# A change to a kernel

A Trainium2 kernel in raw Bass. Each change is traced through the code before it is run; then its result is given, and at the end why.

## The inputs

From the reference program:

~~~python
D_MODEL = 1024
BATCH = 1
SEQ = 2048
DEPTH = 1
HEAD_DIM = 64
NSA_HEADS = 8
NSA_KV_GROUPS = 2
NSA_GROUP_SIZE = NSA_HEADS // NSA_KV_GROUPS
CMP_BLOCK = 32
CMP_STRIDE = 16
CMP_HIDDEN = 128
SEL_BLOCK = 64
SEL_TOPK = 8
WINDOW = 512
NSA_Q_BLOCK = 64
FORCED_SCORE = 1e9
DIFF_HEADS = 4
DIFF_Q_BLOCK = 128
MOE_GROUPS = 4
EXPERTS_PER_GROUP = 4
N_EXPERTS = MOE_GROUPS * EXPERTS_PER_GROUP
MOE_TOPK = 2
EXPERT_FF = D_MODEL // 8
RMS_EPS = 1e-6
SUBLN_EPS = 1e-5
NEG_INF = -1e30
N_ALIBI_HEADS = NSA_HEADS + DIFF_HEADS
NSA_Q_COLS = NSA_HEADS * HEAD_DIM
NSA_KV_COLS = NSA_KV_GROUPS * HEAD_DIM
NSA_GATE_COLS = 3 * NSA_HEADS
DIFF_QK_COLS = DIFF_HEADS * 2 * HEAD_DIM
DIFF_V_COLS = DIFF_HEADS * 2 * HEAD_DIM
IN_COLS = NSA_Q_COLS + 6 * NSA_KV_COLS + NSA_GATE_COLS + 2 * DIFF_QK_COLS + DIFF_V_COLS + 2 * D_MODEL
kernel_name = 'hybrid_nsa_diffattn_hier_moe'
_drawn_inputs = setup_inputs
def setup_inputs(seed: int = 0) -> dict:
    key = jax.random.key(seed)
    ks = jax.random.split(key, 24)
    D, L, HD = D_MODEL, DEPTH, HEAD_DIM
    def nrm(k, shape, scale):
        return jax.random.normal(k, shape, jnp.float32) * scale
    def gain(k, shape):
        return 1.0 + 0.02 * jax.random.normal(k, shape, jnp.float32)
    return {
        'x': nrm(ks[0], (BATCH, SEQ, D), 1.0),
        'norm1_g': gain(ks[1], (L, D)),
        'w_in': nrm(ks[2], (L, D, IN_COLS), D ** -0.5),
        'cmp_pe': nrm(ks[3], (L, 2, CMP_BLOCK, HD), 0.02),
        'cmp_w1': nrm(ks[4], (L, 2, CMP_BLOCK * HD, CMP_HIDDEN), (CMP_BLOCK * HD) ** -0.5),
        'cmp_b1': nrm(ks[5], (L, 2, CMP_HIDDEN), 0.02),
        'cmp_w2': nrm(ks[6], (L, 2, CMP_HIDDEN, HD), CMP_HIDDEN ** -0.5),
        'cmp_b2': nrm(ks[7], (L, 2, HD), 0.02),
        'diff_lambda': nrm(ks[8], (L, 4, HD), 0.1),
        'diff_subln_g': gain(ks[9], (L, 2 * HD)),
        'w_branch_a': nrm(ks[10], (L, NSA_HEADS * HD, D), (NSA_HEADS * HD) ** -0.5),
        'w_branch_b': nrm(ks[11], (L, DIFF_HEADS * 2 * HD, D), (DIFF_HEADS * 2 * HD) ** -0.5),
        'w_out': nrm(ks[12], (L, D, D), D ** -0.5),
        'norm2_g': gain(ks[13], (L, D)),
        'router_grp_w': nrm(ks[14], (L, D, MOE_GROUPS), D ** -0.5),
        'router_grp_b': nrm(ks[15], (L, MOE_GROUPS), 0.01),
        'router_exp_w': nrm(ks[16], (L, D, MOE_GROUPS, EXPERTS_PER_GROUP), D ** -0.5),
        'router_exp_b': nrm(ks[17], (L, MOE_GROUPS, EXPERTS_PER_GROUP), 0.01),
        'exp_w_gate': nrm(ks[18], (L, N_EXPERTS, D, EXPERT_FF), D ** -0.5),
        'exp_w_up': nrm(ks[19], (L, N_EXPERTS, D, EXPERT_FF), D ** -0.5),
        'exp_w_down': nrm(ks[20], (L, N_EXPERTS, EXPERT_FF, D), EXPERT_FF ** -0.5),
        'final_norm_g': gain(ks[21], (D,)),
    }
def setup_inputs(seed=0):
    import zlib
    import numpy as np
    out = dict(_drawn_inputs(seed))
    spreads = {}
    factors = {'cmp_pe': 22.096,
     'cmp_b1': 8.0,
     'cmp_b2': 5.906,
     'diff_subln_g': 3.529,
     'router_grp_b': 64.0,
     'router_exp_b': 21.008,
     'final_norm_g': 7.514,
     'norm2_g': 3.836}
    for name, (base, spread) in spreads.items():
        noise = np.random.default_rng([zlib.crc32(name.encode()), seed]).standard_normal(out[name].shape)
        drawn = base * np.exp(spread * noise) if base else spread * noise
        out[name] = __import__('jax').numpy.asarray(drawn.astype(out[name].dtype))
    for name, factor in factors.items():
        out[name] = (out[name] * factor).astype(out[name].dtype)
    return out
~~~

## The kernel

This version passes the check below. Parts that the changes do not touch are left out, as marked.

~~~python
from contextlib import contextmanager
import numpy as np
from concourse.alu_op_type import AluOpType
D = 1024
T = 2048
P = 128
HD = 64
DT = D // P
NT = T // P
NCH = T // 512
NSA_HEADS, GROUPS, PAIRS = 8, 2, 4
DIFF_HEADS = 4
N_ALIBI = NSA_HEADS + DIFF_HEADS
CMP_BLOCK, CMP_STRIDE, CMP_HIDDEN = 32, 16, 128
NCMP = (T - CMP_BLOCK) // CMP_STRIDE + 1
SEL_BLOCK, SEL_TOPK, WINDOW = 64, 8, 512
# ... lines 17 to 23 stand in the diff
LAM_INIT = 0.8 - 0.6 * float(np.exp(-0.3 * 0))
V_SEL, V_WIN, V_GATE, V_DIFF = 0, 128, 256, 280
VCOLS = 280 + 512
# ... lines 27 to 41 left out
def norm_and_v_projection(nc, d, ident, half, xnT, sums, w, w_in, spilled, v_stored):
# ... lines 43 to 47 left out
    HALF, HK, HC, RING = NT // 2, DT // 2, VCOLS // 2, 6
    USED = (0, 2, 1, 5, 4, 6, 7)
    with ExitStack() as ctx:
# ... lines 51 to 56 left out
        stat = ctx.enter_context(nc.sbuf_tensor("p1_stat", [P, 2, 4], fp32))
# ... lines 58 to 64 left out
        x_t = d["x"].rearrange("(n p) d -> n p d", p=P)
# ... lines 66 to 77 left out
        def _(sp):
            def load(m):
                sp.dma_start(xin[:, m % 2, :], x_t[tile(m)]).then_inc(x_in[m % 2], 16)
            def store(q):
                for t, n in ((1, 6), (0, 7)):
                    sp.wait_ge(summed, 7 * q + n)
# ... lines 84 to 120 left out
        def _(pool):
            def root(m):
                pool.wait_ge(var_ready, m + 1)
                nc.gpsimd.tensor_tensor(stat[:, m % 2, 2:3], stat[:, m % 2, 1:2], half[:, 0:1], ALU.pow).then_inc(rstd_ready, 1)
# ... lines 125 to 140 left out
        def _(dve):
            def scale(m):
# ... lines 143 to 147 left out
                nc.vector.tensor_scalar(stat[:, b, 1:2], stat[:, b, 0:1], 1.0 / D, RMS_EPS, ALU.mult, ALU.add).then_inc(var_ready, 1)
                dve.wait_ge(rstd_ready, m + 1)
# ... lines 150 to 171 left out
            def add(q, to, i, other, after=0):
                dve.wait_ge(made, 7 * q + i + 1)
                if after:
                    dve.wait_ge(summed, 7 * q + after)
                nc.vector.tensor_tensor(to, pv[(7 * q + i) % RING][:, 0:HC], other, ALU.add).then_inc(summed, 1)
# ... lines 177 to 214 left out
        def _(pe):
# ... lines 216 to 222 left out
            def product(q, i):
# ... lines 224 to 226 left out
                tokens, weights = ((b11, a11), (b21, a12), (t2, s2), (t1, s1), (t3, s3), (b22, s4), (t4, a22))[i]
# ... lines 228 to 240 left out
                if n >= RING:
# ... lines 242 to 244 left out
                    else:
                        pe.wait_ge(summed, 7 * before + USED[j])
# ... lines 247 to 259 left out
def t_projection(nc, d, xnT, sums, w, w_in, spilled, v_stored):
# ... lines 261 to 265 left out
    HK, HT, QK, QT, UNITS = DT // 2, T // 2, DT // 4, 256, 8
# ... lines 267 to 272 left out
    with ExitStack() as ctx:
        sem = ctx.enter_context(phase_semaphores(nc, [*w_in, *spilled, *v_stored]))
        sb = lambda name, shape: ctx.enter_context(nc.sbuf_tensor("p2_" + name, shape, fp32))
# ... lines 276 to 279 left out
        spare = sb("spare", [P, 2, 512])
        qscale = sb("qscale", [P, PAIRS])
        bank = [[ctx.enter_context(nc.psum_tensor(f"p2_{n}{b}", [P, 512], fp32)) for n in "abc"] for b in range(2)]
# ... lines 283 to 294 left out
        tokens = [xnT[:, 0:HK, 0:HT], sums[1][:], xnT[:, HK:DT, 0:HT], sums[2][:], sums[0][:], xnT[:, HK:DT, HT:T], sums[3][:]]
# ... lines 296 to 323 left out
        def wait_place(eng, n):
# ... lines 325 to 329 left out
            else:
                slot, use = final_block(u, *{0: (0, 0), 1: (1, 1), 3: (1, 0)}[i])
                if use:
                    eng.wait_ge(stored[slot], 16 * use)
        @block.sync
        def _(sp):
# ... lines 336 to 338 left out
            def store(u, half, cols):
# ... lines 340 to 346 left out
                slot = final_block(u, half, cols)[0]
# ... lines 348 to 403 left out
        def _(pe):
# ... lines 405 to 410 left out
            def product(n, k):
                to = bank[n % 2][{1: 0, 6: 0, 7: 0, 4: 0, 5: 1, 3: 1, 2: 2}[k]]
# ... lines 413 to 492 left out
        def _(dve):
# ... lines 494 to 512 left out
            def combine(n):
# ... lines 514 to 525 left out
                if i == 4:
                    slot, use = final_block(u, 0, 1)
# ... lines 528 to 582 left out
def compress(nc, d, s, sem):
# ... lines 584 to 589 left out
    NJ = CMP_BLOCK // 2
    span = CMP_STRIDE * (NCMP - 1) + 1
    with ExitStack() as ctx:
# ... lines 593 to 601 left out
        spread = ctx.enter_context(nc.sbuf_tensor("c_spread", [P, NJ, CMP_HIDDEN], fp32))
# ... lines 603 to 621 left out
        hid_ready = sem("c_hid_ready")
# ... lines 623 to 655 left out
        def _(pe):
# ... lines 657 to 664 left out
            def add_rows(v):
                pe.wait_ge(pe_w1_ready, v + 1)
                if v == 1:
                    pe.wait_ge(bias_ready, 1)
                nc.tensor.matmul(pb[:, v:v + 1], pe_w1[:, v, :], ones[:], start=True, stop=True).then_inc(pb_ready, 1)
# ... lines 670 to 716 left out
def compressed_attention(nc, d, s, sem):
# ... lines 718 to 736 left out
    with ExitStack() as ctx:
        sb = lambda name, shape: ctx.enter_context(nc.sbuf_tensor("a_" + name, shape, fp32))
        prob = [sb(f"prob{k}", [P, GROUPS, 4, P]) for k in range(4)]
        gated = [sb(f"gated{k}", [P, GROUPS, 4, P]) for k in range(2)]
# ... lines 741 to 895 left out
        def _(dve):
            count = [0]
            def link(op):
                count[0] += 1
                op.then_inc(chain, 1)
                dve.wait_ge(chain, count[0])
# ... lines 902 to 917 left out
            def gate(n):
# ... lines 919 to 921 left out
                total, rate, weight = (stat[:, n % 4, k] for k in (2, 3, 4))
# ... lines 923 to 1034 left out
def copiers(flats, segs, cycles, seg_cycle):
# ... lines 1036 to 1038 left out
    row = 0
    for n, (_, _, _, _, nb, _) in enumerate(segs):
# ... lines 1041 to 1043 left out
        if n + 1 == len(segs) or segs[n + 1][0:3] != segs[n][0:3]:
            exping[c + 1] = exping.get(c + 1, 0) + GROUPS * (row * P + 400)
            row = 0
# ... lines 1047 to 1060 left out
def sparse_attention(nc, d, s):
# ... lines 1062 to 1092 left out
    with ExitStack() as ctx:
        sb = lambda name, shape: ctx.enter_context(nc.sbuf_tensor("b_" + name, shape, fp32))
# ... lines 1095 to 1110 left out
        masked, scores_ready, scaled, max_ready, exp_done, inverted, rate_ready, turned, dve_copied, act_copied, \
            used, out_done, half_summed, y_ready = (nc.alloc_semaphore("b_" + n) for n in (
# ... lines 1113 to 1115 left out
        def slot(u, branch, j):
# ... lines 1117 to 1123 left out
        def _(sp):
            def load(k):
                sp.wait_ge(scores_ready, GROUPS * (last_seg[(last_unit[k - 2], "W")] + 1))
                load_queries(sp, d, s, k)
                sp.wait_ge(scaled, GROUPS * (last_seg[(last_unit[k - 2], "S")] + 1))
                load_distances(sp, d, s, k)
# ... lines 1130 to 1191 left out
        def _(pe):
# ... lines 1193 to 1210 left out
            def turn(f):
                u, kind, kb, tiles = flats[f]
# ... lines 1213 to 1231 left out
            def values(f):
                u, kind, kb, tiles = flats[f]
# ... lines 1234 to 1255 left out
        def _(act):
# ... lines 1257 to 1264 left out
            def copy(f):
                u, kind, _, tiles = flats[f]
# ... lines 1267 to 1286 left out
        def _(dve):
            def scale(n, g):
# ... lines 1289 to 1298 left out
                if branch == "S":
                    at = sel_at(u // PAIRS) + k0 * P
                    away = sel[:, j, g, at:at + nb * P]
                    to = slot(u, branch, j)[:, g, k0 * P:(k0 + nb) * P]
                else:
                    at = k0 * P + WINDOW - t * P
                    away = wdist[:, at:at + nb * P]
                    to = slot(u, branch, j)[:, g, 0:nb * P]
# ... lines 1307 to 1320 left out
            def copy(f):
                u, kind, _, tiles = flats[f]
# ... lines 1323 to 1351 left out
def differential_attention(nc, d, s):
# ... lines 1353 to 1389 left out
    with ExitStack() as ctx:
        sb = lambda name, shape: ctx.enter_context(nc.sbuf_tensor("d_" + name, shape, fp32))
# ... lines 1392 to 1408 left out
        bias_ready, scores_ready, scaled, max_ready, exp_done, inverted, ratio_ready, combined, turned, \
            copied, used, out_done, squared, lam_step, lam_exp, rms_step = (nc.alloc_semaphore("d_" + n) for n in (
# ... lines 1411 to 1602 left out
def transpose_branches(nc, d, s):
# ... lines 1604 to 1610 left out
    with ExitStack() as ctx:
# ... lines 1612 to 1614 left out
        var_ready, rstd_ready, normed, b_turned = (nc.alloc_semaphore("t_" + n) for n in ("var_ready", "rstd_ready", "normed", "b_turned"))
# ... lines 1616 to 1636 left out
        def _(pool):
            pool.wait_ge(var_ready, 1)
            nc.gpsimd.tensor_tensor(rstd[:], var[:], s.half[:, 0:1].to_broadcast([P, NT]), ALU.pow).then_inc(rstd_ready, 1)
        @block.vector
        def _(dve):
            def normalize():
                dve.wait_ge(rstd_ready, 1)
# ... lines 1644 to 1646 left out
            nc.vector.tensor_scalar(var[:], s.ssq[:, :, LAST], 1.0 / P, SUBLN_EPS, ALU.mult, ALU.add).then_inc(var_ready, 1)
# ... lines 1648 to 1681 left out
def merge_branches(nc, d, s):
    from concourse import mybir
    from contextlib import ExitStack
    fp32 = mybir.dt.float32
    ALU = mybir.AluOpType
    ACT = mybir.ActivationFunctionType
    NS, OUT_RING, SUMS_FROM = len(MERGE_STEPS), 4, 2 * DT
# ... lines 1689 to 1698 stand in the diff
        def _(sp):
            for n, (c, m) in enumerate(MERGE_STEPS):
                sp.wait_ge(gated, n + 1)
                if n + GATE_RING < NS:
                    load_gates(sp, d, s, n + GATE_RING)
                sp.wait_ge(summed, n + 1)
# ... lines 1705 to 1715 left out
        def _(pe):
            for n, (c, m) in enumerate(MERGE_STEPS):
# ... lines 1718 to 1722 left out
                if n >= 2:
                    pe.wait_ge(gated, n - 1)
# ... lines 1725 to 1727 left out
                mm.then_inc(y_ready, 1)
        @block.scalar
        def _(act):
            for n in range(NS):
                act.wait_ge(s.gates_in[n % GATE_RING], 32 * (n // GATE_RING + 1))
                x = s.gates_T[:, n % GATE_RING]
                nc.scalar.activation(x, x, ACT.Sigmoid).then_inc(sig_ready, 1)
        @block.vector
        def _(dve):
            HK = DT // 2
# ... lines 1738 to 1746 left out
            for n in range(NS):
                dve.wait_ge(y_ready, n + 1)
                dve.wait_ge(sig_ready, n + 1)
                if n >= 2:
                    dve.wait_ge(summed, n - 1)
                for k in range(2):
                    op = nc.vector.tensor_tensor(part[:, n % 2, k, :], s.gates_T[:, n % GATE_RING, k, :], ps[n % 2][k][:], ALU.mult)
                op.then_inc(gated, 1)
                if n >= SUMS_FROM and n - SUMS_FROM < 4:
# ... lines 1756 to 1772 stand in the diff
    fp32 = mybir.dt.float32
    ALU = mybir.AluOpType
    ACT = mybir.ActivationFunctionType
    NR = NG + NG * NE
    NP, HK, RING = NT // 2, DT // 2, 5
    USED = (0, 1, 2, 3, 5, 6, 7)
    RESULTS = ((2, 0, 0), (5, 1, 1), (6, 0, 1), (7, 1, 0))
    with ExitStack() as ctx:
        sem = ctx.enter_context(phase_semaphores(nc))
        sb = lambda name, shape: ctx.enter_context(nc.sbuf_tensor("o_" + name, shape, fp32))
# ... lines 1783 to 1786 left out
        x, h, xg = sb("x", [P, 2, D]), sb("h", [P, 2, D]), sb("xg", [P, 2, D])
# ... lines 1788 to 1795 left out
        h_stored = [sem(f"o_h_stored{b}") for b in range(2)]
        xg_stored = [sem(f"o_xg_stored{b}") for b in range(2)]
        const_in, ss_ready, made, kept_first, summed, added, ss_done, var_ready, rstd_ready, scaled, xg_ready, turned, xgT_ready, \
# ... lines 1799 to 1805 stand in the diff
            return slice(half * 512, (half + 1) * 512)
        def at(b, half):
            return [(t, c) for _, t, c in RESULTS].index((b, half)) + 1
        @block.sync
        def _(sp):
            def load_x(k):
                for b in range(2):
                    sp.dma_start(x[:, b, :], x_t[2 * k + b]).then_inc(x_in[b], 16)
# ... lines 1814 to 1816 left out
            for n, (k, b) in enumerate(tiles):
                sp.wait_ge(added, 4 * k + max(at(b, 0), at(b, 1)))
                sp.dma_start(h_t[n], h[:, b, :]).then_inc(h_stored[b], 16)
                if b == 1:
# ... lines 1821 to 1824 left out
                    for c in range(2):
                        sp.wait_ge(xg_ready, n + c)
                        sp.dma_start(xg_t[n - 1 + c], xg[:, c, :]).then_inc(xg_stored[c], 16)
# ... lines 1828 to 1830 left out
        def token_sums(engine, eng, k):
# ... lines 1832 to 1836 left out
            engine.tensor_tensor(s1, a21, a22, ALU.add).then_inc(ss_ready, 1)
            eng.wait_ge(ss_ready, 4 * k + 1)
            engine.tensor_tensor(s2, s1, a11, ALU.subtract).then_inc(ss_ready, 1)
            engine.tensor_tensor(s3, a11, a21, ALU.subtract).then_inc(ss_ready, 1)
            eng.wait_ge(ss_ready, 4 * k + 3)
            engine.tensor_tensor(s4, a12, s2, ALU.subtract).then_inc(ss_ready, 1)
        @block.gpsimd
        def _(pool):
            def residual(k, m):
                n, b, half = RESULTS[m]
                pool.wait_ge(x_in[b], 16 * (k + 1))
                pool.wait_ge(summed, 7 * k + n)
                y = h[:, b, columns(half)]
                nc.gpsimd.tensor_tensor(y, y, x[:, b, columns(half)], ALU.add).then_inc(added, 1)
            def root(k, b):
                pool.wait_ge(var_ready, 2 * k + b + 1)
                nc.gpsimd.tensor_tensor(stat[:, b, 2:3], stat[:, b, 1:2], s.half[:, 0:1], ALU.pow).then_inc(rstd_ready, 1)
            pool.wait_ge(ss_ready, 4)
# ... lines 1855 to 1863 left out
        def _(pe):
            def product(k, i):
# ... lines 1866 to 1869 left out
                tokens, weights = ((a11, b11), (s2, t2), (a12, b21), (s3, t3), (s1, t1), (s4, b22), (a22, t4))[i]
# ... lines 1871 to 1873 left out
                if i == 1:
                    pe.wait_ge(ss_ready, 4 * k + 4)
                if n == 1:
                    pe.wait_ge(s.ts_ready, 4)
                if n >= RING:
# ... lines 1879 to 1881 left out
                    else:
                        pe.wait_ge(summed, 7 * before + USED[j])
# ... lines 1884 to 1917 left out
        def _(act):
            def squares(k, b):
                act.wait_ge(added, 4 * k + max(at(b, 0), at(b, 1)))
# ... lines 1921 to 1923 left out
            def scale(k, b):
                act.wait_ge(rstd_ready, 2 * k + b + 1)
# ... lines 1926 to 1928 left out
                nc.scalar.activation(xg[:, b, :], h[:, b, :], ACT.Copy, scale=stat[:, b, 2:3]).then_inc(scaled, 1)
            def keep(k):
                act.wait_ge(made, 7 * k + 1)
                if k >= 2:
                    act.wait_ge(summed, 7 * (k - 2) + 2)
# ... lines 1934 to 1953 left out
        def _(dve):
            def sums(k):
                p1, u2, u3, u4 = (kept[:, k % 2, m, :] for m in range(4))
                c11, c12, c21, c22 = (h[:, m // 2, columns(m % 2)] for m in range(4))
                def add(out, i, other, after=0):
                    dve.wait_ge(made, 7 * k + i + 1)
                    if after:
                        dve.wait_ge(summed, 7 * k + after)
                    nc.vector.tensor_tensor(out, ps[(7 * k + i) % RING][:], other, ALU.add).then_inc(summed, 1)
# ... lines 1963 to 1976 left out
            def variance(k, b):
                dve.wait_ge(ss_done, 2 * k + b + 1)
                nc.vector.tensor_scalar(stat[:, b, 1:2], stat[:, b, 0:1], 1.0 / D, RMS_EPS, ALU.mult, ALU.add).then_inc(var_ready, 1)
            def apply_gain(k, b):
                dve.wait_ge(scaled, 2 * k + b + 1)
                nc.vector.tensor_tensor(xg[:, b, :], xg[:, b, :], gain[:], ALU.mult).then_inc(xg_ready, 1)
# ... lines 1983 to 1999 left out
ROUTE_CONST = ("before", "tokens", "steps_of", "lane", "tile_doubles", "tile_numbers")
def load_experts(eng, d, s, g):
    eng.dma_start(s.wgu[g % 2][:], d["w_gu"][g]).then_inc(s.gu_in[g], 16)
def load_down(eng, d, s, g):
    eng.dma_start(s.wd[:, g % 3 * NE * D:(g % 3 + 1) * NE * D], d["w_down"][g]).then_inc(s.d_in[g], 16)
def fetch(nc, pool, d, s, b, tokens, number):
    import concourse.bass as bass
    nc.gpsimd.tensor_copy(s.now[b][:], tokens).then_inc(s.index_ready, 1)
    pool.wait_ge(s.index_ready, number)
    pool.sem_inc(s.fetched, 1)
    nc.gpsimd.indirect_dma_start(s.x[b][:], None, d["xg"], bass.IndirectOffsetOnAxis(ap=s.now[b][:], axis=0)).then_inc(s.gathered[b], 16)
def choose_experts(nc, d, s):
    from concourse import mybir
    from contextlib import ExitStack
    fp32, i32 = mybir.dt.float32, mybir.dt.int32
# ... lines 2015 to 2018 left out
    with ExitStack() as ctx:
        sem = ctx.enter_context(phase_semaphores(nc))
        def sb(name, shape):
            return ctx.enter_context(nc.sbuf_tensor("r_" + name, shape, fp32))
        ones = sb("ones", [P, P])
        constants = [sb(n, [P, k]) for n, k in zip(ROUTE_CONST, (P, NT, NT, P, MAXT + 1, MAXT + 1))]
        before, tokens, steps_of, lane, doubles, numbers = constants
# ... lines 2026 to 2036 left out
        bounds, at_least, at_least_g = sb("bounds", [P, NX]), sb("at_least", [P, MAXT, NX]), sb("at_least_g", [P, MAXT, NG])
        expert, group_of, third, local = (sb(n, [P, MAXT]) for n in ("expert", "group_of", "third", "local"))
        place, masked = sb("place", [P, NT, NX]), sb("masked", [P, NT, NX])
        slot = sb("slot", [P, NT, 2])
# ... lines 2041 to 2047 stand in the diff
        const_in, chain, exp_ready, group_ready, counted, hot_ready, table_ready, index_copied = (
            sem("r_" + n) for n in ("const_in", "chain", "exp_ready", "group_ready", "counted", "hot_ready", "table_ready", "index_copied"))
# ... lines 2050 to 2059 left out
        def _(pool):
            pool.wait_ge(index_copied, 1)
# ... lines 2062 to 2083 left out
        def _(dve):
            count = [0]
            def link(op):
                count[0] += 1
                op.then_inc(chain, 1)
                dve.wait_ge(chain, count[0])
# ... lines 2090 to 2104 left out
            dve.sem_inc(exp_ready, 1)
# ... lines 2106 to 2122 left out
            dve.sem_inc(group_ready, 1)
            link(nc.vector.tensor_tensor(w2[:], v2[:], v1[:], ALU.subtract))
            dve.wait_ge(exp_ready, 2)
            dve.sem_inc(exp_ready, 1)
# ... lines 2127 to 2136 left out
            wide_sum, step = (ahead, other), 1
            while step < NT:
# ... lines 2139 to 2141 left out
                wide_sum, step = (b, a), 2 * step
# ... lines 2143 to 2170 left out
            nc.vector.tensor_tensor(tile_hot[:].rearrange("p t k n -> p (t k) n"), hi.unsqueeze(2).to_broadcast([P, 2 * NT, MAXT]),
                                    numbers[:, 0:MAXT].unsqueeze(1).to_broadcast([P, 2 * NT, MAXT]), ALU.is_equal)
            link(nc.vector.scalar_tensor_tensor(out=lo, in0=hi, scalar=-float(P), in1=slots, op0=ALU.mult, op1=ALU.add))
            for c in range(NCH):
                ts = slice(4 * c, 4 * c + 4)
                hot = tile_hot[:, ts].rearrange("p t k n -> p (t k) n")
                nc.vector.tensor_tensor(lo_hot[:, ts].rearrange("p t k n -> p (t k) n"), lane[:].unsqueeze(1).to_broadcast([P, 8, P]),
                                        lane_of[:, ts].rearrange("p t k -> p (t k)").unsqueeze(2).to_broadcast([P, 8, P]), ALU.is_equal)
                nc.vector.tensor_tensor(put[:, ts, :, 1].rearrange("p t k n -> p (t k) n"), hot,
                                        weight[:, ts].rearrange("p t k -> p (t k)").unsqueeze(2).to_broadcast([P, 8, MAXT]), ALU.mult)
# ... lines 2181 to 2190 stand in the diff
                                         base[:, 0:NG].unsqueeze(1).to_broadcast([P, MAXT, NG]), ALU.is_ge))
            link(nc.vector.tensor_reduce(expert[:], at_least[:], AX.X, ALU.add))
            link(nc.vector.tensor_reduce(group_of[:], at_least_g[:], AX.X, ALU.add))
            link(nc.vector.scalar_tensor_tensor(out=local[:], in0=group_of[:], scalar=-float(NE), in1=expert[:], op0=ALU.mult, op1=ALU.add))
            link(nc.vector.tensor_scalar(local[:], local[:], float(NE - 1), None, ALU.add))
            nc.vector.tensor_copy(s.pick[:, 0:MAXT], local[:])
            link(nc.vector.tensor_scalar(third[:], group_of[:], float(NG), -3.0 * NE, ALU.is_equal, ALU.mult))
# ... lines 2198 to 2200 left out
def experts(nc, d, s):
# ... lines 2202 to 2204 left out
    fp32, i32 = mybir.dt.float32, mybir.dt.int32
# ... lines 2206 to 2208 left out
    with ExitStack() as ctx:
        def sb(name, shape, dt=fp32):
            return ctx.enter_context(nc.sbuf_tensor("e_" + name, shape, dt))
        def register_ends(eng):
            return [eng.value_load(s.first[0:1, g:g + 1], min_val=g, max_val=MAXT // 2 - 1) for g in range(NG + 1)]
        x, xT = s.x, sb("xT", [P, DT, P])
        act_out, hid, hidT = sb("act", [P, FF]), sb("hid", [P, FF]), sb("hidT", [P, P])
        y = [sb(f"y{b}", [P, D]) for b in range(2)]
        pgu = ctx.enter_context(nc.psum_tensor("e_pgu", [P, 2 * FF], fp32))
        px = [ctx.enter_context(nc.psum_tensor(f"e_px{k}", [P, 4, P], fp32)) for k in range(2)]
# ... lines 2219 to 2230 stand in the diff
            for g in range(1, NG):
                if g == 1:
                    sp.wait_ge(x_turned, 1)
                else:
                    sp.wait_ge(group_done, g - 1)
                load_experts(sp, d, s, g)
                if g == 1:
                    load_down(sp, d, s, 1)
# ... lines 2239 to 2257 stand in the diff
            ends = register_ends(pe)
            def turn_x(i, b):
                pe.wait_ge(gathered[b], 16 * i + 16)
                for dt in range(DT):
                    mm = nc.tensor.transpose(px[dt // 4][:, dt % 4, :], x[b][:, dt * P:(dt + 1) * P], s.ident[:])
                mm.then_inc(x_turned, 1)
            def down(i, b):
                at = pe.value_load(s.down[0:1, bass.ds(2 * i + b, 1)], min_val=0, max_val=3 * NE - 1)
                pe.wait_ge(hidT_ready, 2 * i + b + 1)
                pe.wait_ge(y_copied, 4 * i + 2 * b + 2)
                for c in range(2):
                    mm = nc.tensor.matmul(py[c][:], hidT[:], s.wd[:, bass.ds(at * D + c * 512, 512)], start=True, stop=True)
                mm.then_inc(y_ready, 1)
            pe.wait_ge(cleared, 1)
            turn_x(0, 0)
            for g in range(NG):
                pe.wait_ge(s.gu_in[g], 16)
                pe.wait_ge(s.d_in[g], 16)
                with pe.Fori(ends[g], ends[g + 1]) as i:
                    for b in range(2):
                        at = pe.value_load(s.pick[0:1, bass.ds(2 * i + b, 1)], min_val=0, max_val=NE - 1)
                        pe.wait_ge(xT_ready, 4 * i + 2 * b + 2)
# ... lines 2280 to 2282 left out
                        mm.then_inc(gu_ready, 1)
                        turn_x(i + b, 1 - b)
                        down(i, b)
                        pe.wait_ge(hid_ready, 2 * i + b + 1)
                        nc.tensor.transpose(ph[:], hid[:], s.ident[:]).then_inc(hid_turned, 1)
                pe.wait_ge(hid_turned, 2 * ends[g + 1])
                pe.sem_inc(group_done, 1)
            down(ends[NG], 0)
        @block.scalar
        def _(act):
            ends = register_ends(act)
            def copy_x(n):
                act.wait_ge(x_turned, n + 1)
# ... lines 2296 to 2305 stand in the diff
                    act.wait_ge(gu_ready, 2 * i + b + 1)
                    nc.scalar.activation(act_out[:], pgu[:, 0:FF], ACT.Silu).then_inc(silu_done, 1)
# ... lines 2308 to 2323 stand in the diff
            def copy_x(n):
                dve.wait_ge(x_turned, n + 1)
# ... lines 2326 to 2332 stand in the diff
                for b in range(2):
                    n = 2 * i + b
                    dve.wait_ge(silu_done, n + 1)
                    nc.vector.scalar_tensor_tensor(out=hid[:], in0=act_out[:], scalar=s.weight[:, bass.ds(n, 1)], in1=pgu[:, FF:2 * FF],
                                                   op0=ALU.mult, op1=ALU.mult).then_inc(hid_ready, 1)
                    copy_x(n + 1)
                    dve.wait_ge(hid_turned, n + 1)
                    nc.vector.tensor_copy(hidT[:], ph[:]).then_inc(hidT_ready, 1)
# ... lines 2341 to 2411 stand in the diff
                    normalize(t - 1)
            normalize(NT - 1)
class OnChip:
    pass
def program(nc, d, out):
    from concourse import mybir
    from contextlib import ExitStack
    fp32 = mybir.dt.float32
    d["projT"] = nc.dram_tensor("projT", [2 * T_GATE, P, T], fp32, kind="Internal").ap()
    d["qkT"], d["gT"] = d["projT"][0:T_GATE], d["projT"][T_GATE:2 * T_GATE]
    d["later"] = nc.dram_tensor("later_tokens", [7, P, DT // 2, 512], fp32, kind="Internal").ap()
    d["vsw"] = nc.dram_tensor("vsw_spill", [P, NT, V_DIFF], fp32, kind="Internal").ap()
    d["vd"] = nc.dram_tensor("vd_spill", [P, NT, DIFF_HEADS * P], fp32, kind="Internal").ap()
# ... lines 2425 to 2433 stand in the diff
        s = OnChip()
        s.ident = sb(ctx, "ident", [P, P])
        s.half = sb(ctx, "half", [P, 1])
        const_in = nc.alloc_semaphore("const_in")
# ... lines 2438 to 2455 left out
        with ExitStack() as attention:
# ... lines 2457 to 2508 left out
            with ExitStack() as merge:
                s.yaT = sb(merge, "yaT", [P, 4, T])
                s.ybT = sb(merge, "ybT", [P, 4, T])
# ... lines 2512 to 2514 left out
                s.w_merge_in = [nc.alloc_semaphore(f"w_merge_in{m}") for m in range(DT)]
                s.gates_in = [nc.alloc_semaphore(f"gates_in{b}") for b in range(GATE_RING)]
# ... lines 2517 to 2526 stand in the diff
        s.wd = sb(ctx, "wd", [P, 3 * NE * D])
        s.x = [sb(ctx, f"e_x{b}", [P, D]) for b in range(2)]
        s.now = [sb(ctx, f"e_now{b}", [P, 1], mybir.dt.int32) for b in range(2)]
# ... lines 2530 to 2537 left out
def lay_out(inputs):
# ... lines 2539 to 2557 left out
    row = lambda n: np.ascontiguousarray(np.broadcast_to(f(n).reshape(1, -1), (P, D)))
    r["w_out"] = np.ascontiguousarray(tiled(f("w_out")[0]))
    r["norm2_row"], r["final_row"] = row("norm2_g"), row("final_norm_g")
    r["w_router"] = np.ascontiguousarray(tiled(np.concatenate([f("router_grp_w")[0], f("router_exp_w")[0].reshape(D, -1)], 1)))
    br = np.concatenate([f("router_grp_b")[0], f("router_exp_b")[0].reshape(-1)])
    r["b_router"] = np.ascontiguousarray(np.broadcast_to(br, (P, br.size)))
    wg = np.stack([f("exp_w_gate")[0], f("exp_w_up")[0]])
    wg = wg.reshape(2, NG, NE, DT, P, FF).transpose(1, 4, 2, 3, 0, 5)
# ... lines 2566 to 2572 stand in the diff
    r["tile_doubles"], r["tile_numbers"] = row_of(2 * n), row_of(n)
    nj = CMP_BLOCK // 2
    r["cmp_pe"] = np.ascontiguousarray(f("cmp_pe")[0].reshape(2, nj, P).transpose(2, 0, 1))
    r["cmp_w1"] = np.ascontiguousarray(f("cmp_w1")[0].reshape(2, nj, P, CMP_HIDDEN).transpose(0, 2, 1, 3))
    r["cmp_b1"] = np.ascontiguousarray(f("cmp_b1")[0].T)
    w2, b2 = f("cmp_w2")[0], f("cmp_b2")[0]
    w2k = np.zeros((P, GROUPS, P), np.float32)
# ... lines 2580 to 2620 left out
~~~

## The check

Each version is built for the chip and then run in the instruction-level simulator with its race detector on. The run must end, and the outputs must be finite and agree with the reference within bounds. A version can fail by a data race, a semaphore race, a deadlock, NaN or inf, wrong values, a read of memory that it has not written, or a refusal by the build. The simulator fills memory that was never written with NaN and refuses most reads of bytes that still belong to an earlier tile.

## Change 1, to the kernel above

~~~diff
--- before.py
+++ after.py
@@ -17,7 +17,6 @@
 NBLK = T // SEL_BLOCK
 NG, NE, FF = 4, 4, 128
 MAXT = 52
-NSLOT = MAXT * P
 RMS_EPS, SUBLN_EPS = 1e-6, 1e-5
 NEG = -1e30
 FORCED = 1e9
@@ -1689,10 +1688,9 @@
     with ExitStack() as ctx:
         stage = ctx.enter_context(nc.sbuf_tensor("m_stage", [P, OUT_RING, 512], fp32))
         part = ctx.enter_context(nc.sbuf_tensor("m_part", [P, 2, 2, 512], fp32))
-        zeros = s.b_q[0][:].rearrange("p i c -> p (i c)")
         ps = [[ctx.enter_context(nc.psum_tensor(f"m_ps{b}{k}", [P, 512], fp32)) for k in range(2)] for b in range(2)]
-        zeroed, y_cleared, sig_ready, y_ready, gated, summed = (nc.alloc_semaphore("m_" + n) for n in (
-            "zeroed", "y_cleared", "sig_ready", "y_ready", "gated", "summed"))
+        sig_ready, y_ready, gated, summed = (nc.alloc_semaphore("m_" + n) for n in (
+            "sig_ready", "y_ready", "gated", "summed"))
         stored = [nc.alloc_semaphore(f"m_stored{b}") for b in range(OUT_RING)]
         block = ctx.enter_context(nc.Block())
         @block.sync
@@ -1756,17 +1754,11 @@
                     weight_sum(n - SUMS_FROM)
         @block.gpsimd
         def _(pool):
-            nc.gpsimd.memset(zeros, 0.0).then_inc(zeroed, 1)
-            pool.wait_ge(zeroed, 1)
-            y_t = d["y"].rearrange("(n p) c -> n p c", p=P)
-            for n in range(2 * NT, MAXT):
-                nc.gpsimd.dma_start(y_t[n], zeros).then_inc(y_cleared, 16)
             for n in range(NS):
                 pool.wait_ge(gated, n + 1)
                 if n >= OUT_RING:
                     pool.wait_ge(stored[n % OUT_RING], 16 * (n // OUT_RING))
                 nc.gpsimd.tensor_tensor(stage[:, n % OUT_RING, :], part[:, n % 2, 0, :], part[:, n % 2, 1, :], ALU.add).then_inc(summed, 1)
-            pool.wait_ge(y_cleared, 16 * (MAXT - 2 * NT))
 def project_and_route(nc, d, s):
     from concourse import mybir
     from contextlib import ExitStack
@@ -1799,7 +1791,7 @@
             logits_ready, logits_taken = (sem("o_" + n) for n in (
                 "const_in", "ss_ready", "made", "kept_first", "summed", "added", "ss_done", "var_ready", "rstd_ready", "scaled",
                 "xg_ready", "turned", "xgT_ready", "logits_ready", "logits_taken"))
-        x_t, h_t, xg_t = (a.rearrange("(n p) c -> n p c", p=P) for a in (d["x"], d["h"], d["xg"]))
+        x_t, h_t, xg_t = (a.rearrange("(n p) c -> n p c", p=P) for a in (d["x"], d["h"][0:T], d["xg"]))
         block = ctx.enter_context(nc.Block())
         tiles = [(k, b) for k in range(NP) for b in range(2)]
         def columns(half):
@@ -2041,7 +2033,7 @@
         tile_hot, tile_of, lane_of = sb("tile_hot", [P, NT, 2, MAXT]), sb("tile_of", [P, NT, 2]), sb("lane_of", [P, NT, 2])
         lo_hot = sb("lo_hot", [P, NT, 2, P])
         put = sb("put", [P, NT, 2, 2, MAXT])
-        weight = sb("weight", [P, NT, 2])
+        weight, spare, empty = sb("weight", [P, NT, 2]), sb("spare", [P, 1]), sb("empty", [P, MAXT])
         pc = ctx.enter_context(nc.psum_tensor("r_pc", [P, NT, NX], fp32))
         pn = ctx.enter_context(nc.psum_tensor("r_pn", [P, NT, NX], fp32))
         pm = ctx.enter_context(nc.psum_tensor("r_pm", [P, 2, MAXT], fp32))
@@ -2181,10 +2173,13 @@
                 nc.vector.tensor_tensor(put[:, ts, :, 0], tile_hot[:, ts],
                                         tokens[:, ts].unsqueeze(2).unsqueeze(3).to_broadcast([P, 4, 2, MAXT]), ALU.mult).then_inc(hot_ready, 1)
             dve.wait_ge(table_ready, 1)
-            nc.vector.tensor_copy(s.index[:], pm[:, 0, :]).then_inc(index_copied, 1)
+            nc.vector.tensor_scalar(s.index[:], pm[:, 0, :], -1.0, 0.0, ALU.add, ALU.max).then_inc(index_copied, 1)
             nc.vector.tensor_copy(s.weight[:], pm[:, 1, :])
-            link(nc.vector.tensor_scalar(slot[:], slot[:], float(P), None, ALU.add))
-            link(nc.vector.tensor_copy(s.slot[:], slot[:]))
+            link(nc.vector.tensor_scalar(spare[:], tokens[:, NT - 1:NT], float(P), None, ALU.add))
+            link(nc.vector.tensor_scalar(empty[:], pm[:, 0, :], 0.0, None, ALU.is_equal))
+            link(nc.vector.scalar_tensor_tensor(out=empty[:], in0=empty[:], scalar=spare[:, 0:1], in1=pm[:, 0, :], op0=ALU.mult, op1=ALU.add))
+            nc.vector.tensor_scalar(s.row[:, 0:1], spare[:], -1.0, None, ALU.add)
+            nc.vector.tensor_scalar(s.row[:, 1:MAXT + 1], empty[:], -1.0, None, ALU.add)
             link(nc.vector.tensor_tensor(at_least[:], numbers[:, 0:MAXT].unsqueeze(2).to_broadcast([P, MAXT, NX]),
                                          base_x[:].rearrange("p g e -> p (g e)").unsqueeze(1).to_broadcast([P, MAXT, NX]), ALU.is_ge))
             link(nc.vector.tensor_tensor(at_least_g[:], numbers[:, 0:MAXT].unsqueeze(2).to_broadcast([P, MAXT, NG]),
@@ -2219,12 +2214,11 @@
         ph = ctx.enter_context(nc.psum_tensor("e_ph", [P, P], fp32))
         py = [ctx.enter_context(nc.psum_tensor(f"e_py{k}", [P, 512], fp32)) for k in range(2)]
         gathered = s.gathered
-        y_stored = [nc.alloc_semaphore(f"e_y_stored{b}") for b in range(2)]
-        h_in, x_turned, xT_ready, gu_ready, silu_done, hid_ready, hid_turned, hidT_ready, y_ready, y_copied, \
+        to = [sb(f"to{b}", [P, 1], i32) for b in range(2)]
+        blank, row_ready, spread, x_turned, xT_ready, gu_ready, silu_done, hid_ready, hid_turned, hidT_ready, y_ready, y_copied, \
             group_done, cleared, step = (nc.alloc_semaphore("e_" + n) for n in (
-                "h_in", "x_turned", "xT_ready", "gu_ready", "silu_done", "hid_ready", "hid_turned", "hidT_ready",
+                "blank", "row_ready", "spread", "x_turned", "xT_ready", "gu_ready", "silu_done", "hid_ready", "hid_turned", "hidT_ready",
                 "y_ready", "y_copied", "group_done", "cleared", "step"))
-        y_t = d["y"].rearrange("(n p) c -> n p c", p=P)
         block = ctx.enter_context(nc.Block())
         @block.sync
         def _(sp):
@@ -2239,19 +2233,37 @@
                     load_down(sp, d, s, 2)
                 if g == 3:
                     load_down(sp, d, s, 3)
-            h_t = d["h"].rearrange("(n p) c -> p n c", p=P)
-            for k in range(4):
-                sp.dma_start(s.h[:, 4 * k:4 * k + 4, :], h_t[:, 4 * k:4 * k + 4, :]).then_inc(h_in, 16)
-            sp.wait_ge(h_in, 16 * 4)
         @block.gpsimd
         def _(pool):
             ends = register_ends(pool)
+            def add_rows(i, b):
+                nc.gpsimd.tensor_copy(to[b][:], s.row[:, bass.ds(2 * i + b, 1)]).then_inc(row_ready, 1)
+                pool.wait_ge(row_ready, 2 * i + b + 1)
+                pool.sem_inc(step, 1)
+                pool.wait_ge(y_copied, 4 * i + 2 * b + 4)
+                pool.sem_inc(step, 1)
+                pool.wait_ge(spread, 32 * i + 16 * b + 32)
+                pool.sem_inc(step, 1)
+                nc.gpsimd.indirect_dma_start(d["h"], bass.IndirectOffsetOnAxis(ap=to[b][:], axis=0), y[b][:], None,
+                                             compute_op=ALU.add).then_inc(spread, 16)
+            for b in range(2):
+                nc.gpsimd.memset(y[b][:], 0.0).then_inc(blank, 1)
+                nc.gpsimd.tensor_copy(to[b][:], s.row[:, 0:1]).then_inc(blank, 1)
+                pool.wait_ge(blank, 2 * b + 2)
+                if b == 1:
+                    pool.wait_ge(spread, 16)
+                nc.gpsimd.indirect_dma_start(d["h"], bass.IndirectOffsetOnAxis(ap=to[b][:], axis=0), y[b][:], None,
+                                             compute_op=ALU.add).then_inc(spread, 16)
             with pool.Fori(1, ends[NG] + 1) as i:
                 for b in range(2):
                     pool.wait_ge(x_turned, 2 * i + b - 1)
                     pool.sem_inc(step, 1)
                     fetch(nc, pool, d, s, b, s.index[:, bass.ds(2 * i + b, 1)], 2 * i + b + 1)
+                    add_rows(i - 1, b)
             pool.wait_ge(gathered[1], 16 * ends[NG] + 16)
+            pool.sem_inc(step, 1)
+            add_rows(ends[NG], 0)
+            pool.wait_ge(spread, 32 * ends[NG] + 48)
             pool.sem_inc(step, 1)
         @block.tensor
         def _(pe):
@@ -2296,10 +2308,9 @@
                 nc.scalar.activation(xT[:, 4:8, :], px[1][:], ACT.Copy).then_inc(xT_ready, 1)
             def store(i, b):
                 act.wait_ge(y_ready, 2 * i + b + 1)
-                act.wait_ge(y_stored[b], 16 * i + 16)
+                act.sem_inc(step, 1)
+                act.wait_ge(spread, 32 * i + 16 * b + 16)
                 nc.scalar.activation(y[b][:, 0:512], py[0][:], ACT.Copy).then_inc(y_copied, 1)
-                act.wait_ge(y_copied, 4 * i + 2 * b + 4)
-                act.dma_start(y_t[2 * i + b], y[b][:]).then_inc(y_stored[b], 16)
             copy_x(0)
             with act.Fori(0, ends[NG]) as i:
                 for b in range(2):
@@ -2308,16 +2319,10 @@
                     copy_x(2 * i + b + 1)
                     store(i, b)
             store(ends[NG], 0)
-            act.wait_ge(y_stored[0], 16 * ends[NG] + 32)
-            act.sem_inc(step, 1)
-            act.wait_ge(y_stored[1], 16 * ends[NG] + 16)
-            act.sem_inc(step, 1)
         @block.vector
         def _(dve):
             ends = register_ends(dve)
             dve.sem_inc(y_copied, 2)
-            for b in range(2):
-                dve.sem_inc(y_stored[b], 16)
             nc.vector.memset(hidT[:], 0.0).then_inc(hidT_ready, 1)
             dve.wait_ge(hidT_ready, 1)
             dve.sem_inc(cleared, 1)
@@ -2326,7 +2331,8 @@
                 nc.vector.tensor_copy(xT[:, 0:4, :], px[0][:]).then_inc(xT_ready, 1)
             def copy_y(i, b):
                 dve.wait_ge(y_ready, 2 * i + b + 1)
-                dve.wait_ge(y_stored[b], 16 * i + 16)
+                dve.sem_inc(step, 1)
+                dve.wait_ge(spread, 32 * i + 16 * b + 16)
                 nc.vector.tensor_copy(y[b][:, 512:D], py[1][:]).then_inc(y_copied, 1)
             copy_x(0)
             with dve.Fori(0, ends[NG]) as i:
@@ -2341,71 +2347,59 @@
                     copy_y(i, b)
             copy_y(ends[NG], 0)
 def finish(nc, d, s, out):
-    import concourse.bass as bass
     from concourse import mybir
     from contextlib import ExitStack
-    fp32, i32 = mybir.dt.float32, mybir.dt.int32
+    fp32 = mybir.dt.float32
     ALU = mybir.AluOpType
     ACT = mybir.ActivationFunctionType
-    NB = 4
+    AHEAD = 6
     with ExitStack() as ctx:
         h = s.h
-        y = s.wgu[0][:].rearrange("p (n k c) -> p n k c", n=NB, k=2)
         square = ctx.enter_context(nc.sbuf_tensor("f_square", [P, D], fp32))
         gain = ctx.enter_context(nc.sbuf_tensor("f_gain", [P, D], fp32))
         stat = ctx.enter_context(nc.sbuf_tensor("f_stat", [P, NT, 4], fp32))
         gain_in = nc.alloc_semaphore("f_gain_in")
-        y_in = [nc.alloc_semaphore(f"f_y_in{b}") for b in range(NB)]
+        h_in = [nc.alloc_semaphore(f"f_h_in{b}") for b in range(AHEAD)]
         stored = nc.alloc_semaphore("f_stored")
-        paired, added, ss_ready, var_ready, rstd_ready, done = (nc.alloc_semaphore("f_" + n) for n in (
-            "paired", "added", "ss_ready", "var_ready", "rstd_ready", "done"))
+        ss_ready, var_ready, rstd_ready, done = (nc.alloc_semaphore("f_" + n) for n in ("ss_ready", "var_ready", "rstd_ready", "done"))
+        h_t = d["h"][0:T].rearrange("(n p) c -> n p c", p=P)
         out_t = out[0].rearrange("(n p) c -> n p c", p=P)
         block = ctx.enter_context(nc.Block())
         @block.sync
         def _(sp):
+            def load(t):
+                sp.dma_start(h[:, t, :], h_t[t]).then_inc(h_in[t % AHEAD], 16)
+            load(0)
+            load(1)
             sp.dma_start(gain[:], d["final_row"]).then_inc(gain_in, 16)
+            for t in range(2, AHEAD):
+                load(t)
             for t in range(NT):
+                if t + AHEAD < NT:
+                    load(t + AHEAD)
                 sp.wait_ge(done, t + 1)
                 sp.dma_start(out_t[t], h[:, t, :]).then_inc(stored, 16)
             sp.wait_ge(stored, 16 * NT)
         @block.gpsimd
         def _(pool):
-            def fetch(t):
-                if t >= NB:
-                    pool.wait_ge(added, t - NB + 1)
-                for k in range(2):
-                    nc.gpsimd.indirect_dma_start(y[:, t % NB, k, :], None, d["y"], bass.IndirectOffsetOnAxis(ap=s.slot[:, t, k:k + 1], axis=0)).then_inc(y_in[t % NB], 16)
-            for t in range(NB - 1):
-                fetch(t)
             for t in range(NT):
-                if t + NB - 1 < NT:
-                    fetch(t + NB - 1)
                 pool.wait_ge(var_ready, t + 1)
                 nc.gpsimd.tensor_tensor(stat[:, t, 2:3], stat[:, t, 1:2], s.half[:, 0:1], ALU.pow).then_inc(rstd_ready, 1)
         @block.scalar
         def _(act):
             for t in range(NT):
-                act.wait_ge(added, t + 1)
+                act.wait_ge(h_in[t % AHEAD], 16 * (t // AHEAD + 1))
                 if t >= 1:
                     act.wait_ge(ss_ready, t)
                 nc.scalar.activation(square[:], h[:, t, :], ACT.Square, accum_out=stat[:, t, 0:1]).then_inc(ss_ready, 1)
         @block.vector
         def _(dve):
-            def add(t):
-                dve.wait_ge(y_in[t % NB], 32 * (t // NB + 1))
-                pair = y[:, t % NB]
-                nc.vector.tensor_tensor(pair[:, 0, :], pair[:, 0, :], pair[:, 1, :], ALU.add).then_inc(paired, 1)
-                dve.wait_ge(paired, t + 1)
-                nc.vector.tensor_tensor(h[:, t, :], h[:, t, :], pair[:, 0, :], ALU.add).then_inc(added, 1)
             def normalize(t):
                 dve.wait_ge(rstd_ready, t + 1)
                 nc.vector.scalar_tensor_tensor(out=h[:, t, :], in0=h[:, t, :], scalar=stat[:, t, 2:3], in1=gain[:],
                                                op0=ALU.mult, op1=ALU.mult).then_inc(done, 1)
             dve.wait_ge(gain_in, 16)
-            add(0)
             for t in range(NT):
-                if t + 1 < NT:
-                    add(t + 1)
                 dve.wait_ge(ss_ready, t + 1)
                 nc.vector.tensor_scalar(stat[:, t, 1:2], stat[:, t, 0:1], 1.0 / D, RMS_EPS, ALU.mult, ALU.add).then_inc(var_ready, 1)
                 if t >= 1:
@@ -2425,9 +2419,8 @@
     d["mergedT"] = nc.dram_tensor("mergedT", [DT, P, T], fp32, kind="Internal").ap()
     d["ycT"] = nc.dram_tensor("yc_compressed", [PAIRS, P, T], fp32, kind="Internal").ap()
     d["yaT"] = nc.dram_tensor("yaT_spill", [PAIRS, P, T], fp32, kind="Internal").ap()
-    d["h"] = nc.dram_tensor("h", [T, D], fp32, kind="Internal").ap()
+    d["h"] = nc.dram_tensor("h", [T + P, D], fp32, kind="Internal").ap()
     d["xg"] = nc.dram_tensor("xg", [T, D], fp32, kind="Internal").ap()
-    d["y"] = nc.dram_tensor("y", [NSLOT, D], fp32, kind="Internal").ap()
     with ExitStack() as ctx:
         def sb(scope, name, shape, dt=fp32):
             return scope.enter_context(nc.sbuf_tensor(name, shape, dt))
@@ -2517,10 +2510,10 @@
                 transpose_branches(nc, d, s)
                 merge_branches(nc, d, s)
             project_and_route(nc, d, s)
-        s.slot = sb(ctx, "slot", [P, NT, 2], mybir.dt.int32)
         s.pick = sb(ctx, "pick", [P, MAXT], mybir.dt.int32)
         s.down = sb(ctx, "down", [P, MAXT + 1], mybir.dt.int32)
         s.index = sb(ctx, "index", [P, MAXT], mybir.dt.int32)
+        s.row = sb(ctx, "row", [P, MAXT + 1], mybir.dt.int32)
         s.weight = sb(ctx, "weight", [P, MAXT])
         s.first = sb(ctx, "first", [P, NG + 1], mybir.dt.int32)
         s.wgu = [sb(ctx, f"wgu{b}", [P, NE * DT * 2 * FF]) for b in range(2)]
@@ -2566,7 +2559,7 @@
     r["w_gu"] = np.ascontiguousarray(wg.reshape(NG, P, NE * DT * 2 * FF))
     r["w_down"] = np.ascontiguousarray(f("exp_w_down")[0].reshape(NG, NE, FF, D).transpose(0, 2, 1, 3).reshape(NG, FF, NE * D))
     r["before"] = (np.arange(P)[:, None] < np.arange(P)[None, :]).astype(np.float32)
-    r["tokens"] = (np.arange(NT)[None, :] * P + np.arange(P)[:, None]).astype(np.float32)
+    r["tokens"] = (np.arange(NT)[None, :] * P + np.arange(P)[:, None] + 1).astype(np.float32)
     row_of = lambda a: np.ascontiguousarray(np.broadcast_to(a.astype(np.float32), (P, a.size)))
     r["steps_of"], r["lane"] = row_of(np.arange(NT) * P), row_of(np.arange(P))
     n = np.arange(MAXT + 1)
~~~

### Trace

1. The hunks, in order.
   - `NSLOT` goes.
   - `merge_branches` drops `zeros`, `zeroed`, `y_cleared`, the clearing DMAs and their final wait.
   - `project_and_route` takes `d["h"][0:T]`.
   - `choose_experts` adds `spare` and `empty`, shifts `s.index` by one and writes `s.row`.
   - `experts` replaces the stores to `d["y"]` by scatter-adds into `d["h"]` on semaphore `spread`. It adds `to`, `blank` and `row_ready`, and drops the loads of `s.h`.
   - `finish` loads `h` itself on six semaphores `h_in`, and drops the gathers and adds.
   - `d["h"]` grows to T + P rows, and `d["y"]` and `s.slot` go.
   - `s.row` is [P, 53] int32, and `tokens` gains 1.

2. Merge. The pool lines for `stage` keep `gated`, `stored` and `summed`. The removed wait guarded only the clearing of `d["y"]`, which has no reader left. It closes.

3. Table values. For p = 0, `tokens[:, 15]` is 1921, `spare` is 2049 and `s.row[:, 0]` is 2048, the first extra row. For p = 127 it is 2175, the last row of T + P = 2176. A used slot holds token + 1, `is_equal` gives 0, and subtracting 1 returns the token. An empty slot gives 0 + 2049 + p, so row 2048 + p. `s.index` of an empty slot is max(-1, 0) = 0, in range. Each `link` waits before `spare` or `empty` is read. The int32 writes are to SBUF, and the only PSUM operand of each instruction is `pm`.

4. Is `s.row` one column off? `add_rows(0, 0)` reads column 0 while tile 0 is in column 1. However, `hidT` is cleared first and that gives `hidT_ready` 1, so `down(0, 0)` multiplies zeros. The result numbered n therefore belongs to tile n - 1, which matches the columns. The removed `slot + P` did the same shift. With `ends[NG]` at most 25, the last column is 50 and the last fetch index is 51; both fit.

5. Duplicate rows in one scatter. The DMA page of the Trainium skill says a repeated index loses addends. One tile serves one expert, through one `pick`, and a token chooses an expert once. Empty places use 2048 + p, distinct per partition. No row repeats.

6. The count of `spread`. The blank scatters take it to 16, then 32, with `wait_ge(spread, 16)` between. Result n waits for 16n + 32 and adds 16. For n = 0 that is 32 to 48, for n = 9 it is 176 to 192, and for n = 2e it is 32e + 32 to 32e + 48, the final wait. One scatter is in flight at a time, so the accumulates neither overlap nor share counts.

7. Reuse of `y[b]` and `to[b]`. The copies of result n wait for 16n + 16. Scatter n - 2 ends at 32 + 16(n - 1) = 16n + 16, which is exact. For n = 0 the value 16 is the first blank scatter, and for n = 1 the value 32 is the second. Before `to[b]` is rewritten for n, scatter n - 1 had waited for 16n + 16, so scatter n - 2 is done. `y_copied` starts at 2, so 2n + 4 means both halves of result n.

8. Can the pool block the gathers? At i = 1, b = 0 it fetches tile 2, then waits for result 0. The PE needs only tile 1 for `turn_x(0, 1)` before `down(0, 0)`. Fetch 3 precedes `add_rows(0, 1)`. Fetch 4 follows result 1, and the PE asks for tile 4 only in trip n = 3, after `down(0, 1)`. No cycle appears.

9. Who writes rows 2048 to 2175 of `d["h"]`? `h_t` covers rows 0 to T - 1 and no printed line writes the rest, yet `compute_op=ALU.add` reads its destination. NaN plus zero would stay in those rows. `finish` reads only `d["h"][0:T]`, so outputs stay clean. Whether the accumulate's own read of these rows is refused cannot be settled from the printed lines, so a real suspicion stays open.

10. `finish`, semaphore `h_in`. The prologue issues `load(0)` to `load(5)`, one per semaphore. Loop trip t = 0 then runs `load(t + AHEAD)`, which is `load(6)`, before `sp.wait_ge(done, 1)`. Its semaphore is `h_in[6 % 6]`, the one `load(0)` uses. Between the two, SP has no wait at all.

11. Does anything order them? The scalar engine waits `h_in[0] >= 16` for tile 0. The increments that can meet it are 16 from `load(0)` and 16 from `load(6)`. The DMA page states that completion is not FIFO per issuing engine, and that two DMAs in flight sharing one semaphore can pass a wait early by mixed engine completions. So 16 can be reached with part of tile 0 missing. Destinations `h[:, 0]` and `h[:, 6]` differ, so the fault lies in the semaphore count, and through it in the read of tile 0.

12. Later trips. At t = 1, `done >= 1` has been seen. `normalize(0)` runs after `ss_ready >= 2`, so `Square` of tile 1 has run and `h_in[1] >= 16` was consumed before `load(7)`. At t = 9, `load(15)` on `h_in[3]` follows `done >= 9`; `normalize(8)` follows tile 9's square, hence its load. Trips 1 to 9 are ordered, and only the pair 0 and 6 is exposed. The old code fetched NB - 1 = 3 ahead and waited for `added` before reusing a semaphore.

13. Remaining operands of `finish`. `gain_in` precedes `normalize`. `done` guards each output store. The final pool wait on `spread` stands before the h loads of the next block. These are in order.

14. Weighing. The scatter protocol holds. The unordered pair `load(0)` and `load(6)` on `h_in[0]` exists in program order whatever the data, and a detector of semaphore races should report the wait for 16. The unwritten spare rows come earlier in time, but their refusal is not established. The forecast is a semaphore race at `act.wait_ge(h_in[0], 16)`, with an unwritten read or NaN in the spare rows as the alternative.

Verdict before the run: it fails with a semaphore race (chance of passing: 12 in 100).

### Result

The version failed with a semaphore race.

~~~text
SemaphoreRace: Activation (I-27370) waits for semaphore $158 f_h_in0 >= 16, which can be met by SP (I-27283) (incremented it to 16) and also by SP (I-27290) (incremented it to 32): on hardware the wait may pass after either.
~~~

## Trying a fix

Steps 10 and 11 found this fault. SP I-27283 is `load(0)`, which reaches 16; I-27290, seven DMAs later with `gain` among them, is `load(6)`, which reaches 32. Activation I-27370 is tile 0's wait. `load(t + AHEAD)` must follow the wait on `done`, which is already ordered after tile t's square.

~~~diff
--- before.py
+++ after.py
@@ -2376,7 +2376,7 @@
                 load(t)
             for t in range(NT):
+                sp.wait_ge(done, t + 1)
                 if t + AHEAD < NT:
                     load(t + AHEAD)
-                sp.wait_ge(done, t + 1)
                 sp.dma_start(out_t[t], h[:, t, :]).then_inc(stored, 16)
             sp.wait_ge(stored, 16 * NT)
~~~

`done` at t + 1 follows `normalize(t)`, hence `ss_ready` at t + 1 and the scalar engine's wait on `h_in[t % AHEAD]`. Every second and third load on a semaphore then follows the wait before it. Counts and space are unchanged, and tiles 0 to 5 need no `done`, so no cycle forms. The `spread` counts hold by step 6. The remaining risk is the unwritten rows 2048 to 2175 of `d["h"]`, read by the accumulate. Chance of passing: 77 in 100.

The patched version passed the check.

The run confirms that moving `sp.wait_ge(done, t + 1)` ahead of `load(t + AHEAD)` removes the race and leaves no other failure; the patched version was not run on a chip. It cures the fault. It orders slightly more than the fault needs: `load(t + AHEAD)` now waits for `normalize(t)` in every trip, although trips 1 to 9 were already ordered. The rest of the change stays, and the printed lines show no other place to mend.

## Why change 1 failed

An increment that a wait for at least a count did not count is safe when it is ordered after that wait, or after the increments that the wait counted. `load(6)` had neither order. The Trainium skill's DMA page gives the reason: two DMAs in flight on one semaphore can fill the count before the first has landed. Before the change, `added` guarded each reuse of a `y_in` semaphore. A chip would be exposed to `Square` reading part of tile 0 too early; that is not run.

The trace in hindsight. Steps 10 and 11 decided it, and they hold. Step 12 also holds: from t = 1 on, the preceding `done` wait orders each reuse, so only tiles 0 and 6 were exposed.

Step 9's doubt about rows 2048 to 2175 is settled for the simulator only. The patched version still accumulates into them and passed, so they brought neither a refusal nor a failing NaN there. The scatter protocol of steps 6 to 8 also stands in the patched version. Step 5 rested on the left-out choice of two different experts per token, and steps 4 and 8 on left-out lines for the preloaded tiles.

To carry over. When loads are issued ahead over a ring of DMA semaphores, check at every reuse that the new increment is ordered after the consumer's wait on the old count, or after the increments which that wait counts. The first loop trip needs the check too, because there the prologue may already have used every semaphore. Different destinations do not excuse a shared count.
